# A change to a kernel

A Trainium2 kernel in raw Bass. Each change is traced through the code before it is run; then its result is given, and at the end why.

## The inputs

From the reference program:

~~~python
D_MODEL = 1024
BATCH = 1
SEQ = 256
DEPTH = 1
D_MIX = D_MODEL
RWKV_WIDTH = D_MIX // 2
RWKV_HEAD_DIM = 64
RWKV_HEADS = RWKV_WIDTH // RWKV_HEAD_DIM
DECAY_LORA = 64
ICLR_LORA = 64
GATE_LORA = 128
GLA_V_WIDTH = D_MIX - RWKV_WIDTH
GLA_HEADS = 4
GLA_DV = GLA_V_WIDTH // GLA_HEADS
GLA_DK = GLA_DV // 2
GLA_K_WIDTH = GLA_HEADS * GLA_DK
GLA_GATE_LORA = 16
GLA_TAU = 16.0
GLA_CHUNK = 16
N_GROUPS = 4
EXPERTS_PER_GROUP = 8
N_EXPERTS = N_GROUPS * EXPERTS_PER_GROUP
TOP_K = 2
D_EXPERT = 512
MOE_BLOCK = 128
RMS_EPS = 1e-6
RWKV_GN_EPS = 64e-5
RWKV_SPLITS = (RWKV_WIDTH, RWKV_WIDTH, RWKV_WIDTH, DECAY_LORA, DECAY_LORA, ICLR_LORA, ICLR_LORA, GATE_LORA)
GLA_SPLITS = (GLA_K_WIDTH, GLA_K_WIDTH, GLA_V_WIDTH, GLA_GATE_LORA, GLA_GATE_LORA, GLA_V_WIDTH)
RWKV_COLS = sum(RWKV_SPLITS)
D_IN_PROJ = RWKV_COLS + sum(GLA_SPLITS)
DEPTH_2 = 2
N_EVEN = (DEPTH_2 + 1) // 2
N_ODD = DEPTH_2 // 2
Q_BLOCK = 128
EPS = 1e-6
SB_HEADS = 8
SB_HEAD_DIM = 64
MLA_HEADS = 8
def setup_inputs(seed=0):
    out = dict(first_inputs(seed))
    for name, value in second_inputs(seed + 1).items():
        if name != "x":
            out[name + "_2"] = value
    return out
def setup_inputs(seed=0):
    import zlib
    import numpy as np
    out = dict(_drawn_inputs(seed))
    spreads = {}
    factors = {'rw_ln_b': 4.122,
     'moe_b_coarse': 3.5,
     'moe_b_fine': 3.016,
     'att_q_latent_norm_2': 5.425,
     'att_kv_latent_norm_2': 3.754,
     'att_q_norm_2': 3.385,
     'att_k_norm_2': 4.162,
     'ssm_norm_2': 42.958,
     'ssm_a_re_2': 200.0,
     'dffn_norm_2': 5.68,
     'moe_norm_2': 4.348,
     'ssm_a_im_2': 2.9,
     'ssm_log_dt_2': 2.913,
     'ssm_b_re_2': 2.863,
     'ssm_b_im_2': 3.255,
     'ssm_c_re_2': 2.995,
     'ssm_c_im_2': 2.827}
    for name, (base, spread) in spreads.items():
        noise = np.random.default_rng([zlib.crc32(name.encode()), seed]).standard_normal(out[name].shape)
        drawn = base * np.exp(spread * noise) if base else spread * noise
        out[name] = jnp.asarray(drawn.astype(out[name].dtype))
    for name, factor in factors.items():
        out[name] = (out[name] * factor).astype(out[name].dtype)
    return out
~~~

## The kernel

This version passes the check below. Parts that the changes do not touch are left out, as marked.

~~~python
from contextlib import ExitStack
import numpy as np
import concourse.bass as bass
from concourse import mybir
F32 = mybir.dt.float32
ALU = mybir.AluOpType
ACT = mybir.ActivationFunctionType
AXX = mybir.AxisListType.X
P = 128
T = 256
TT = T // P
D = 1024
KT = D // P
CH = 64
NCH = T // CH
HD = 64
NH = 8
HP = NH // 2
NLEV = 6
DIRS = 2
W = NH * HD
EXPM = float(np.exp(np.float32(-0.5)))
EPS = 1e-6
GN_EPS = 64e-5
RW_COLS = 1920
GL_Q = RW_COLS
GL_V = GL_Q + 512
GL_GATE = GL_V + 512
GL_OG = GL_GATE + 32
AT_V = 1024
AT_CQ = 1536
AT_KR = AT_CQ + 256 + 128
MR, MN, MQK = 32, 64, 96
N_E1, F1 = 32, 512
N_E2, F2 = 8, 3584
FC = 512
NFC = F2 // FC
CAP = P
HALF = CAP // 2
PAR = {}
# ... lines 41 to 46 left out
NPAR = _n
ROW = {}
# ... lines 49 to 53 left out
NROW = _n
def constants():
# ... lines 56 to 71 left out
    k["reset"] = np.concatenate([np.tile(t % CH != 0, (P, 1)), np.tile(t % CH != CH - 1, (P, 1))], 1)
    k["iota"] = np.tile(np.arange(CAP), (P, 1))
# ... lines 74 to 84 left out
CONST_COLS = {n: a.shape[1] for n, a in constants().items()}
# ... lines 86 to 90 left out
NCONST = _n
class Ring:
    def __init__(self, banks, filled, emptied, stages):
        self.banks, self.filled, self.emptied = banks, filled, emptied
        self.at, n = {}, 0
        for name, count in stages:
            self.at[name] = n
            n += count
        self.total = n
    def bank(self, n):
        return self.banks[n % 4]
    def claim(self, pe, n):
        if n >= 4:
            pe.wait_ge(self.emptied, n - 3)
        return self.banks[n % 4]
    def take(self, eng, n):
        eng.wait_ge(self.filled, n + 1)
        return self.banks[n % 4]
    def landed(self, eng, n):
        eng.wait_ge(self.emptied, n + 1)
class Own:
    def __init__(self, eng, sem):
        self.eng, self.sem, self.n = eng, sem, 0
    def __call__(self, ins):
        ins.then_inc(self.sem, 1)
        self.n += 1
        return self.n
    def settle(self):
        if self.n:
            self.eng.wait_ge(self.sem, self.n)
def block_kernel(nc, a, out):
    ctx = ExitStack()
    with ctx:
        def sb(name, shape, dt=F32, stack=None):
            return (stack or ctx).enter_context(nc.sbuf_tensor(name, shape, dt))
        def sem(name):
            return ctx.enter_context(nc.semaphore(name))
# ... lines 128 to 135 left out
        def pcol(name, i=0, n=1):
            o = PAR[name][0] + i
            return par[:, o:o + n]
        def row(name):
            o, n = ROW[name]
            return rows[:, o:o + n]
        def cst(name, i=0, n=None):
            o, m = C0[name]
            n = m if n is None else n
            return con[:, o + i * n:o + i * n + n]
        ident = cst("ident")
        psum = [ctx.enter_context(nc.psum_tensor(f"ps{i}", [P, 512], F32)) for i in range(8)]
# ... lines 148 to 183 left out
        AR = sb("AR", [P, 4, TT, 2, P], stack=rw)
        BK = sb("BK", [P, 2, 4, T], stack=rw)
        BKh = sb("BKh", [P, 2, 4, T], stack=rw)
        BKt = sb("BKt", [P, 2, W], stack=rw)
        AM = sb("AM", [P, NH, P], stack=rw)
        LN = sb("LN", [P, NH, 2, P], stack=rw)
        MQ = sb("MQ", [P, NH, 2, P], stack=rw)
        L1 = sb("L1", [P, NH, P], stack=rw)
        X = sca[:, 0, :].rearrange("p (h c) -> p h c", h=NH)
        XT = sca[:, 1, :].rearrange("p (h c) -> p h c", h=NH)
        WM = sca[:, 2, :].rearrange("p (h c) -> p h c", h=NH)
        TAM = L1
        Rf = sb("Rf", [P, TT, 4, P], stack=rw)
        GT = sb("GT", [P, NCH, 4, HD], stack=rw)
        Hc = sb("Hc", [P, NCH, 4, HD], stack=rw)
        S = sb("S", [P, NCH, 4, HD], stack=rw)
# ... lines 200 to 249 left out
        over = sb("over", [P, 1], mybir.dt.int32, stack=ffn)
        sel = sb("sel", [P, 2, TT, CAP], stack=ffn)
        selT = sb("selT", [CAP, T], stack=ffn)
        xgT = sb("xgT", [P, 2, KT, CAP], stack=ffn)
        sgx = sb("sgx", [CAP, FC], stack=ffn)
        hsb = sb("hsb", [CAP, FC], stack=ffn)
        hTs = sb("hTs", [P, 4, CAP], stack=ffn)
        yacc = sb("yacc", [CAP, D], stack=ffn)
        ffn.close()
# ... lines 259 to 298 left out
        route_known = sem("route_known")
        gu_read = sem("gu_read")
        down_read = sem("down_read")
        s5_arg = sem("s5_arg")
        s5_val = sem("s5_val")
        s5_mat = sem("s5_mat")
        s5_h = sem("s5_h")
        y_sum = sem("y_sum")
        y_gelu = sem("y_gelu")
        glu_sig = sem("glu_sig")
        out_ready = sem("out_ready")
        out_done = sem("out_done")
        inv_items = 4 + 4 + 2 + (NLEV - 1) * 2 + (NLEV - 2) * 2 + (NLEV - 1) * 2 + 4
        V = Ring(psum[0:4], v_filled, v_emptied, [
            ("ln1", 4), ("gl_z", 2)]
            + [(f"gl{d}_{n}", c) for d in range(DIRS) for n, c in (("q", 2), ("h", 2), ("y", 2))]
            + [("rw_p", 8), ("kk", 2)]
            + [(f"rw{d}_{n}", c) for d in range(DIRS) for n, c in (("t0", inv_items), ("t1", inv_items), ("s", 2), ("y", 2))]
            + [("bonus", 1), ("gate", 2), ("mixT", 4), ("wout", 4), ("ln2", 4), ("route1", 1), ("rank1", 1),
               ("att", 4), ("lat", 2), ("q_up", 4), ("kv_up", 4), ("heads", 3 * NH), ("wout2", 4),
               ("dffn", 4), ("ffn", 4 * NFC), ("ssm", 4), ("u", 2), ("s5", 24), ("glu", 4),
               ("moe", 4), ("route2", 1), ("rank2", 1)])
        S_ = Ring(psum[4:8], s_filled, s_emptied, [
            ("gl_qk", 2), ("gl_v", 2), ("gl_g", 1), ("gl_og", 2), ("gl0_kt", 1), ("gl1_kt", 1),
            ("vt", 2)]
            + [(f"rw{d}_{n}", c) for d in range(DIRS) for n, c in (("lora", 4), ("t0", 8), ("t1", 8))]
            + [("lat", 2), ("sqk", 4), ("sv", 2), ("headsT", 8)]
            + [("pair", 4 * HP)]
            + [("ffn", 4 * NFC), ("glu", 4)])
        class Experts:
            def __init__(self, name, count, nfc, used, last_s, twos=None):
                self.name, self.count, self.nfc, self.used, self.last_s = name, count, nfc, used, last_s
                self.twos = twos
                self.pair = name == "twos"
                self.hid_filled, self.hid_emptied = sem(name + "_hid_filled"), sem(name + "_hid_emptied")
                self.out_filled, self.out_emptied = sem(name + "_out_filled"), sem(name + "_out_emptied")
                self.dense_silu = sem(name + "_dense_silu")
                self.x_filled, self.x_emptied = sem(name + "_x_filled"), sem(name + "_x_emptied")
                self.y_filled, self.y_emptied = sem(name + "_y_filled"), sem(name + "_y_emptied")
                self.z_filled, self.z_emptied = sem(name + "_z_filled"), sem(name + "_z_emptied")
                self.silu, self.sel_ready = sem(name + "_silu"), sem(name + "_sel_ready")
                self.sel_weighted = sem(name + "_sel_weighted")
                full = self.items(False, False)
                self.len = len(full)
                self.first_len = self.len - 1
                self.back = {n: i - self.len for i, n in enumerate(full)}
            def items(self, first, last):
                out = []
                for c in range(self.nfc):
                    out += [f"gate{c}"] + [f"hT{c}"] * (not (first and c == 0)) + [f"up{c}"]
                    if c == self.nfc - 1 and not last:
                        out += ["ga", "gb"]
                    if c == min(1, self.nfc - 1):
                        out += ["selT"]
                return out
            def walk(self, eng, expert):
                expert(0, 0, 2, True, False)
                base = 2 + self.first_len
                with eng.Fori(0, self.count // 2 - 1) as i:
                    expert(i, 1, base + 2 * self.len * i, False, False)
                    expert(i, 2, base + 2 * self.len * i + self.len, False, False)
                i = self.count // 2 - 1
                expert(i, 1, base + 2 * self.len * i, False, True)
                return base + 2 * self.len * i + self.len - 2
            def phase(self, k, first):
                return 2 if first else (2 + self.first_len + (self.len if k == 2 else 0)) % 4
        loads, uses = {}, [0] * 6
        def use(name, i):
            uses[i] += 1
            loads[name] = (i, uses[i])
        for n, i in (("g0", 0), ("g1", 1), ("g2", 2), ("g3", 0), ("r0", 1), ("r1", 2), ("r2", 0), ("r3", 1),
                     ("o0", 2), ("o1", 0)):
            use(n, i)
        moe1_use = list(uses)
        uses = [u + N_E1 // 2 for u in uses]
        for n, i in (("a3", 0), ("a0", 1), ("a1", 2), ("a2", 3), ("p0", 4), ("p1", 5)):
            use(n, i)
        ffn_use = list(uses)
        for u in range(NFC):
            for j in range(3):
                use(f"f{u}_{j}", 3 * (u % 2) + j)
        for n, i in (("s0", 3), ("s1", 4), ("s2", 5)):
            use(n, i)
        moe2_use = list(uses)
        moe1_twos = Experts("twos", N_E1 // 2, 1, moe1_use, S_.at["rw1_t1"] + 7)
        moe1 = Experts("moe1", N_E1, 1, moe1_use, S_.at["rw1_t1"] + 7, moe1_twos)
        moe2 = Experts("moe2", N_E2, NFC, moe2_use, S_.at["glu"] + 3)
# ... lines 386 to 398 left out
        def scores_item(kind, h):
            return V.at["heads"] + 3 * h + ("stick", "latent", "sums").index(kind)
        def pair_item(kind, hp):
            return S_.at["pair"] + 4 * hp + ("turned0", "turned1", "stick", "latent").index(kind)
        def s5_item(kind, i):
            return V.at["s5"] + (2 * i + max(i - 1, 0) if kind == "in" else (23 if i == 7 else 3 * i + 4))
        def arrived(eng, name):
            i, n = loads[name]
            eng.wait_ge(slot_in[i], 16 * n)
            return slot[i]
        win = a["w_in"][0].rearrange("(t p) n -> p t n", p=P)
        ROOTS = ["ln1", "gla", "kk", "gn", "ln2", "lnf", "att", "lat", "heads", "dffn", "ssm", "moe"]
        NORMS = ["ln1", "ln2", "att", "dffn", "ssm", "moe"]
        block = ctx.enter_context(nc.Block())
        @block.sync
        def _(sp):
            def load(name, src, ring=None, item=None):
                if isinstance(ring, Ring):
                    sp.wait_ge(ring.filled, item + 1)
                elif ring is not None:
                    sp.wait_ge(ring, item)
                i, n = loads[name]
                sp.dma_start(slot[i][:, 0:src.shape[1], 0:src.shape[2]], src).then_inc(slot_in[i], 16)
# ... lines 422 to 441 left out
            def unit(parity, gate, up, down, vwait, swait):
                s = 3 * parity
                if vwait is not None:
                    sp.wait_ge(gu_read, vwait)
                sp.dma_start(slot[s][:], gate.rearrange("(t p) n -> p t n", p=P)).then_inc(slot_in[s], 16)
                sp.dma_start(slot[s + 1][:], up.rearrange("(t p) n -> p t n", p=P)).then_inc(slot_in[s + 1], 16)
                if swait is not None:
                    sp.wait_ge(down_read, swait)
                sp.dma_start(slot[s + 2][:].rearrange("p a b -> p (a b)").rearrange("p (t n) -> p t n", t=4),
                             down.rearrange("(t p) n -> p t n", p=P)).then_inc(slot_in[s + 2], 16)
# ... lines 452 to 455 left out
            def pair_of_units(experts_, free):
                for part in range(3):
                    if free is not None and part != 1:
                        sp.wait_ge(down_read if part else gu_read, free)
                    for m, e in enumerate(experts_):
                        w = (g1, u1, d1)[part][bass.ds(e, 1), :, :].rearrange("o k n -> (o k) n") \
                            if free is not None else (g1, u1, d1)[part][e]
                        o = slot[3 * m + part]
                        if part == 2:
# ... lines 465 to 471 left out
            aw = a["att_w_in_2"][0].rearrange("(t p) n -> p t n", p=P)
            load("a3", aw[:, :, 1536:1952], gu_read, N_E1)
            load("a0", aw[:, :, 0:512])
            load("a1", aw[:, :, 512:1024], down_read, N_E1)
# ... lines 476 to 483 left out
            for u in range(NFC):
# ... lines 485 to 495 left out
                unit(u % 2, fg[:, c], fu[:, c], fd[c, :], vw, sw)
            load("s0", a["ssm_w_in_2"][0].rearrange("(t p) n -> p t n", p=P), gu_read, N_E1 + NFC - 1)
            glu = a["ssm_w_glu_2"][0].rearrange("(t p) n -> p t n", p=P)
            for n, k in (("s1", 0), ("s2", 1)):
# ... lines 500 to 521 left out
        def _(pe):
            def mm(o, l, r, start=True, stop=True):
                return nc.tensor.matmul(o, l, r, start=start, stop=stop)
            def turn(n):
                for j in range(4):
                    b = V.claim(pe, n + j)
                    for k in range(2):
                        for t in range(TT):
                            c = (2 * j + k) * P
                            last = nc.tensor.transpose(b[:, k * T + t * P:k * T + t * P + P],
                                                       xn[:, t, c:c + P], ident)
                    last.then_inc(V.filled, 1)
            def project_T(o, w, c, width=P):
                for k in range(KT):
                    last = mm(o, w[:, k, c:c + width], hT[:, k, :], k == 0, k == KT - 1)
                return last
            def project(o, w, t, c, n):
                for k in range(KT):
                    last = mm(o, hT[:, k, t * P:t * P + P], w[:, k, c:c + n], k == 0, k == KT - 1)
                return last
# ... lines 542 to 777 left out
            pe.wait_ge(mixed, 2)
            turn(V.at["mixT"])
            V.landed(pe, V.at["mixT"] + 3)
            def out_proj(names, n):
                for c, name in enumerate(names):
                    w = arrived(pe, name)
                    for t in range(TT):
                        project(V.claim(pe, n + 2 * c + t)[:, :], w, t, 0, 512).then_inc(V.filled, 1)
            out_proj(("o0", "o1"), V.at["wout"])
            def expert(parity, loaded, hid, out_, vn, sn):
                vf, ve, vp = hid
                sf, se, sp_ = out_
                gate, up, down = slot[3 * parity:3 * parity + 3]
                down = down[:].rearrange("p a b -> p (a b)").rearrange("p (t n) -> p t n", t=4)
                pe.wait_ge(slot_in[3 * parity], 16 * loaded[0])
                pe.wait_ge(slot_in[3 * parity + 1], 16 * loaded[1])
                for f in range(4):
                    pe.wait_ge(ve, vn + f - 3)
                    b = V.bank(vp + f)
                    project_T(b[:, 0:T], gate, f * P)
                    project_T(b[:, T:2 * T], up, f * P).then_inc(vf, 1)
                pe.wait_ge(slot_in[3 * parity + 2], 16 * loaded[2])
                pe.wait_ge(ve, vn + 4)
                for t in range(TT):
                    for c in range(2):
                        pe.wait_ge(se, sn + 2 * t + c - 3)
                        b = S_.bank(sp_ + 2 * t + c)
                        for f in range(4):
                            last = mm(b[:, :], hact[:, parity, f, t * P:t * P + P],
                                      down[:, f, c * 512:c * 512 + 512], f == 0, f == 3)
                        last.then_inc(sf, 1)
            def dense(x):
                with pe.Fori(0, x.count * x.nfc // 2) as i:
                    for s in range(2):
                        k = [x.used[3 * s + j] + i + 1 for j in range(3)]
                        expert(s, k, (x.hid_filled, x.hid_emptied, 0), (x.out_filled, x.out_emptied, 0),
                               8 * i + 4 * s + 4, 8 * i + 4 * s + 4)
            def gathered(x):
                columns = [(m, slice(m * HALF, m * HALF + HALF)) for m in range(2)] if x.pair else [(0, slice(0, CAP))]
                def hidden(bank, b, half, parity, arrived_):
                    js = (half, 3 + half) if x.pair else (3 * parity + half,)
                    for j, count in zip(js, arrived_):
                        pe.wait_ge(slot_in[j], 16 * count)
                    for q in range(KT):
                        for m, c_ in columns:
                            last = mm(psum[bank % 4][c_, :], xgT[:, b, q, c_], slot[js[m]][:, q, :], q == 0, q == KT - 1)
                    last.then_inc(x.x_filled, 1)
                def gather(n, b, bank):
                    for j in range(2):
                        if n is not None:
                            pe.wait_ge(x.x_emptied, n + j - 3)
                        o = psum[(bank + j) % 4]
                        for k in range(4):
                            c = (4 * j + k) * P
                            for t in range(TT):
                                last = mm(o[:, k * CAP:k * CAP + CAP], xn[:, t, c:c + P], sel[:, b, t, :],
                                          t == 0, t == 1)
                        last.then_inc(x.x_filled, 1)
                def turn_hidden(n, bank, up_item):
                    pe.wait_ge(x.x_emptied, up_item + 1)
                    o = psum[bank % 4]
                    for f in range(4):
                        last = nc.tensor.transpose(o[:, f * CAP:f * CAP + CAP], hsb[:, f * P:f * P + P], ident)
                    last.then_inc(x.x_filled, 1)
                def down_proj(n, c, parity, arrived_, before):
                    js = (2, 5) if x.pair else (3 * parity + 2,)
                    w = [slot[j][:].rearrange("p a b -> p (a b)").rearrange("p (t n) -> p t n", t=4) for j in js]
                    for j, count in zip(js, arrived_):
                        pe.wait_ge(slot_in[j], 16 * count)
                    pe.wait_ge(x.x_emptied, n + 1)
                    if c == 0 and before is not None:
                        pe.wait_ge(x.y_emptied, 2 * before + 2)
                    for h in range(2):
                        for f in range(4):
                            for m, c_ in columns:
                                last = mm(psum[4 + h][c_, :], hTs[:, f, c_], w[m][:, f, h * 512:h * 512 + 512],
                                          c == 0 and f == 0, c == x.nfc - 1 and f == 3)
                        if c == x.nfc - 1:
                            last.then_inc(x.y_filled, 1)
                def scatter(e):
                    pe.wait_ge(x.y_emptied, 2 * e + 4)
                    for j in range(4):
                        pe.wait_ge(x.z_emptied, 4 * e + j + 1)
                        t, c = j // 2, j % 2
                        mm(psum[6 + j % 2][:, :], selT[:, t * P:t * P + P],
                           yacc[:, c * 512:c * 512 + 512]).then_inc(x.z_filled, 1)
                def loaded(i, k, c, j):
                    if x.pair:
                        return [x.used[3 * m + j] + 2 * i + k + 1 for m in range(2)]
                    u = k * x.nfc + c
                    return [x.used[3 * (u % 2) + j] + x.nfc * i + u // 2 + 1]
                def one(i, k, base, first, last):
                    at = {n: j for j, n in enumerate(x.items(first, last))}
                    ph = x.phase(k, first)
                    b = k % 2
                    e = 2 * i + k
                    for c in range(x.nfc):
                        par = (k * x.nfc + c) % 2
                        n = base + at[f"gate{c}"]
                        if c == 0:
                            pe.wait_ge(x.x_emptied, 2 if first else base + x.back["gb"] + 1)
                        if not (first and c == 0):
                            pe.wait_ge(x.x_emptied, n - 3)
                        hidden(ph + at[f"gate{c}"], b, 0, par, loaded(i, k, c, 0))
                        if f"hT{c}" in at:
                            n = base + at[f"hT{c}"]
                            pe.wait_ge(x.x_emptied, n - 3)
                            turn_hidden(n, ph + at[f"hT{c}"],
                                        base + (at[f"up{c - 1}"] if c else x.back[f"up{x.nfc - 1}"]))
                        n = base + at[f"up{c}"]
                        if not (first and c == 0):
                            pe.wait_ge(x.x_emptied, n - 3)
                        hidden(ph + at[f"up{c}"], b, 1, par, loaded(i, k, c, 1))
                        if f"hT{c}" in at:
                            ki, cc = (k, c - 1) if c else (k - 1, x.nfc - 1)
                            down_proj(base + at[f"hT{c}"], cc, 1 - par,
                                      loaded(i, ki, cc, 2), (e if c else e - 1) if not first else None)
                        if c == x.nfc - 1 and not last:
                            pe.wait_ge(x.sel_ready, e + 2)
                            gather(base + at["ga"], 1 - b, ph + at["ga"])
                        if c == min(1, x.nfc - 1):
                            if not first:
                                scatter(e - 1)
                            pe.wait_ge(x.x_emptied, base + at["selT"] - 3)
                            if x.pair:
                                pe.wait_ge(x.sel_weighted, e + 1)
                            o = psum[(ph + at["selT"]) % 4]
                            for t in range(TT):
                                r = nc.tensor.transpose(o[:, t * P:t * P + P], sel[:, b, t, :], ident)
                            r.then_inc(x.x_filled, 1)
                pe.wait_ge(x.sel_ready, 1)
                gather(None, 0, 0)
                n = x.walk(pe, one)
                pe.wait_ge(x.x_emptied, n - 3)
                up_item = n - len(x.items(False, True)) + x.items(False, True).index(f"up{x.nfc - 1}")
                turn_hidden(n, x.phase(1, False) + len(x.items(False, True)), up_item)
                i = x.count // 2 - 1
                down_proj(n, x.nfc - 1, (x.nfc + x.nfc - 1) % 2, loaded(i, 1, x.nfc - 1, 2), x.count - 1)
                scatter(x.count - 1)
            def experts(x, rank_item):
                pe.wait_ge(ranked, 1 if x is moe1 else 2)
                b = V.claim(pe, rank_item)
                n = x.count
                mm(b[:, 0:n], cst("before"), msk[:, 0, 0:n])
                mm(b[:, n:2 * n], cst("before"), msk[:, 1, 0:n], True, False)
                mm(b[:, n:2 * n], cst("ones"), msk[:, 0, 0:n], False, True)
                mm(b[:, 2 * n:3 * n], cst("ones"), msk[:, 0, 0:n], True, False)
                mm(b[:, 2 * n:3 * n], cst("ones"), msk[:, 1, 0:n], False, True).then_inc(V.filled, 1)
                V.landed(pe, rank_item)
                S_.landed(pe, x.last_s)
                either(pe, x, dense, gathered)
            pe.wait_ge(normed, 2)
            turn(V.at["ln2"])
            V.landed(pe, V.at["ln2"] + 3)
            pe.wait_ge(router_in, 16)
            b = V.claim(pe, V.at["route1"])
            for t in range(TT):
                last = project(b[:, t * 36:t * 36 + 36], wr, t, 0, 36)
            last.then_inc(V.filled, 1)
            experts(moe1, V.at["rank1"])
            pe.wait_ge(normed, 3)
            turn(V.at["att"])
            V.landed(pe, V.at["att"] + 3)
            w = arrived(pe, "a3")
            for t in range(TT):
                project(S_.claim(pe, S_.at["lat"] + t)[:, 0:416], w, t, 0, 416).then_inc(S_.filled, 1)
            for i in range(2):
                w = arrived(pe, f"a{i}")
                for j in range(2):
                    b = S_.claim(pe, S_.at["sqk"] + 2 * i + j)
                    for k in range(2):
                        last = project_T(b[:, k * T:k * T + T], w, (2 * j + k) * P)
                    last.then_inc(S_.filled, 1)
            pe.wait_ge(lat_ready, 1)
            for j in range(2):
                b = V.claim(pe, V.at["lat"] + j)
                for k in range(2 - j):
                    for t in range(TT):
                        c = (2 * j + k) * P
                        last = nc.tensor.transpose(b[:, k * T + t * P:k * T + t * P + P], lat[:, t, c:c + P], ident)
                last.then_inc(V.filled, 1)
            V.landed(pe, V.at["lat"] + 1)
# ... lines 960 to 974 left out
            pe.wait_ge(heads_ready, 1)
            for i, src in enumerate((qh, kh)):
                for j in range(4):
                    b = S_.claim(pe, S_.at["headsT"] + 4 * i + j)
                    for k in range(2):
                        for t in range(TT):
                            last = nc.tensor.transpose(b[0:MQK, k * T + t * P:k * T + t * P + P],
                                                       src[:, t, 2 * j + k, :], ident)
                    last.then_inc(S_.filled, 1)
            def scores(h):
                o, hp = 64 * (h % 2), h // 2
                b = V.claim(pe, scores_item("stick", h))
                mm(b[:, 0:T], sqkT[o:o + 64, 4 + hp, 0:P], sqkT[o:o + 64, hp, :])
                mm(b[:, T:T + P], sqkT[o:o + 64, 4 + hp, P:T], sqkT[o:o + 64, hp, P:T]).then_inc(V.filled, 1)
                b = V.claim(pe, scores_item("latent", h))
                mm(b[:, 0:P], qhT[:, h, 0:P], khT[:, h, 0:P])
                mm(b[:, P:3 * P], qhT[:, h, P:T], khT[:, h, :]).then_inc(V.filled, 1)
            S_.landed(pe, S_.at["headsT"] + 7)
            scores(0)
            for h in range(NH):
# ... lines 995 to 997 left out
                mm(b[:, 0:P], cst("after"), lf[:, 0:P])
                mm(b[:, P:T], cst("after"), lf[:, P:T], True, False)
                mm(b[:, P:T], cst("ones"), lf[:, T:T + P], False, True)
                mm(b[:, T:T + P], cst("after"), lf[:, T:T + P]).then_inc(V.filled, 1)
                if h + 1 < NH:
# ... lines 1003 to 1005 left out
                for k in range(3):
                    last = nc.tensor.transpose(b[:, k * P:k * P + P], mp[:, k * P:k * P + P], ident)
                last.then_inc(S_.filled, 1)
                if h % 2 == 0:
                    pair = S_.claim(pe, pair_item("stick", hp))
                pe.wait_ge(w_ready, h + 1)
                mm(pair[o:o + 64, 0:T], sV[:, 0, h * 64:h * 64 + 64], wT[:, 0:T], True, False)
                last = mm(pair[o:o + 64, P:T], sV[:, 1, h * 64:h * 64 + 64], wT[:, T:T + P], False, True)
                if h % 2 == 0:
                    last.then_inc(w_read, 1)
# ... lines 1016 to 1019 left out
                for k in range(2):
                    o = 64 * k
                    src = pTt[:, k, :]
                    mm(b[o:o + 64, 0:T], mV[:, 0, h - 1 + k, :], src[:, 0:T], True, False)
                    last = mm(b[o:o + 64, P:T], mV[:, 1, h - 1 + k, :], src[:, T:T + P], False, True)
                last.then_inc(S_.filled, 1)
            S_.landed(pe, pair_item("latent", HP - 1))
            out_proj(("p0", "p1"), V.at["wout2"])
            pe.wait_ge(normed, 4)
            turn(V.at["dffn"])
            V.landed(pe, V.at["dffn"] + 3)
            for u in range(NFC):
# ... lines 1032 to 1034 left out
            pe.wait_ge(normed, 5)
            turn(V.at["ssm"])
            V.landed(pe, V.at["ssm"] + 3)
            w = arrived(pe, "s0")
# ... lines 1039 to 1045 left out
            def s5_in(i):
                for m in range(2):
                    j = 2 * i + m
                    o = 32 * (j % 4)
                    b = V.claim(pe, s5_item("in", i) + m)
                    for k in range(2):
                        last = mm(b[:, k * T:k * T + T], bT[o:o + 32, j // 4, k, :], uT[o:o + 32, j // 4, :])
                    last.then_inc(V.filled, 1)
# ... lines 1054 to 1056 left out
            for i in range(8):
                pe.wait_ge(s5_h, i + 1)
                b = V.claim(pe, s5_item("out", i))
                for m in range(2):
                    j = 2 * i + m
                    o = 32 * (j % 4)
                    mm(b[o:o + 32, 0:T], cT[:, j, 0, :], hst[:, m, 0, :], True, False)
                    last = mm(b[o:o + 32, 0:T], cT[:, j, 1, :], hst[:, m, 1, :], False, True)
                last.then_inc(V.filled, 1)
# ... lines 1066 to 1090 left out
        def _(act):
            own = Own(act, act_own)
            def f(o, i, func, bias=0.0, scale=1.0, **k):
                return nc.scalar.activation(o, i, func, bias=bias, scale=scale, **k)
            def root(name, o, i):
                act.wait_ge(meansq, ROOTS.index(name) + 1)
                f(o, i, ACT.Sqrt).then_inc(rooted, 1)
            def empty(n, *moves):
                b = S_.take(act, n)
                for o, pick, scale in moves:
                    last = f(o, pick(b), ACT.Copy, scale=scale)
                last.then_inc(S_.emptied, 1)
# ... lines 1103 to 1167 left out
            root("gn", st[:, 64:80], st[:, 48:64])
            def gates(phase, n, credit, filled, emptied, done):
                for h in range(4):
                    act.wait_ge(filled, n + h + 1)
                    act.wait_ge(emptied, n + h - 1 + credit)
                    b = V.bank(phase + h)
                    f(sg[:, h % 2, :], b[:, 0:T], ACT.Silu).then_inc(done, 1)
            def dense(x):
                with act.Fori(0, x.count * x.nfc) as i:
                    gates(0, 4 * i, 4, x.hid_filled, x.hid_emptied, x.dense_silu)
            def gathered(x):
                def one(i, k, base, first, last):
                    at = {n: j for j, n in enumerate(x.items(first, last))}
                    ph = x.phase(k, first)
                    for c in range(x.nfc):
                        act.wait_ge(x.x_filled, base + at[f"gate{c}"] + 1)
                        if not (first and c == 0):
                            up = at[f"up{c - 1}"] if c else x.back[f"up{x.nfc - 1}"]
                            act.wait_ge(x.x_emptied, base + up + 1)
                        f(sgx[:, :], psum[(ph + at[f"gate{c}"]) % 4][:, :], ACT.Silu).then_inc(x.silu, 1)
                x.walk(act, one)
            root("ln2", st[:, 4:6], st[:, 2:4])
# ... lines 1190 to 1210 left out
            def soft(h):
                act.wait_ge(z_ready, h + 1)
                own(f(za[:, 1, :], za[:, 0, :], ACT.Abs))
                own.settle()
                own(f(za[:, 1, :], za[:, 1, :], ACT.Exp, scale=-1.0))
                own.settle()
                f(za[:, 1, :], za[:, 1, :], ACT.Ln, bias=1.0).then_inc(z_soft, 1)
            def probabilities(h):
                act.wait_ge(maxed, h + 1)
                for q, c in enumerate((slice(0, P), slice(P, 3 * P))):
                    last = f(mp[:, c], mz[:, c], ACT.Exp, bias=st[:, 24 + q:25 + q], scale=MQK ** -0.5,
                             accum_out=st[:, 26 + q:27 + q])
                last.then_inc(p_exp, 1)
# ... lines 1224 to 1264 left out
        def _(dve):
            own = Own(dve, dve_own)
            vec = nc.vector
            def tt(o, x, y, op):
                return vec.tensor_tensor(o, x, y, op)
            def ts(o, x, s1, op0, s2=None, op1=None):
                return vec.tensor_scalar(o, x, s1, s2, op0, op1) if op1 is not None else \
                    vec.tensor_scalar(o, x, s1, None, op0)
            def stt_(o, x, s, y, op0, op1):
                return vec.scalar_tensor_tensor(out=o, in0=x, scalar=s, in1=y, op0=op0, op1=op1)
            def do(ins):
                own(ins)
                own.settle()
            def signal(ins, s, value):
                ins.then_inc(s, 1)
                dve.wait_ge(s, value)
            def flat(x):
                return x.rearrange("p a b -> p (a b)")
            def spread(col, n):
                return col.unsqueeze(2).to_broadcast([col.shape[0], col.shape[1], n])
            def tiled(x, n):
                return x.unsqueeze(1).to_broadcast([x.shape[0], n, x.shape[1]])
            def rooted_(name):
                dve.wait_ge(rooted, ROOTS.index(name) + 1)
            def mean_square(name, i, o, n, eps):
                signal(ts(o, i, 1.0 / n, ALU.mult, eps, ALU.add), meansq, ROOTS.index(name) + 1)
# ... lines 1291 to 1306 left out
            def turned(n, gain=None):
                for j in range(4):
                    b = V.take(dve, n + j)
                    for k in range(2):
                        c = 2 * j + k
                        if gain:
                            last = ts(hT[:, c, :], b[:, k * T:k * T + T], pcol(gain, c), ALU.mult)
                        else:
                            last = vec.tensor_copy(hT[:, c, :], b[:, k * T:k * T + T])
                    last.then_inc(V.emptied, 1)
            def add_out(n):
                for c in range(2):
                    for t in range(TT):
                        b = V.take(dve, n + 2 * c + t)
                        o = x_sb[:, t, c * 512:c * 512 + 512]
                        tt(o, b[:, :], o, ALU.add).then_inc(V.emptied, 1)
                V.landed(dve, n + 3)
# ... lines 1324 to 1574 left out
            def top_two(k, n, t, group):
                do(ts(wexp[:, t, 0:n], wexp[:, t, 0:n], st[:, 20 + t:21 + t], ALU.mult))
                do(stt_(wexp[:, t, 0:n], lm[:, t, 0:n], top[:, t, 1:2], wexp[:, t, 0:n], ALU.is_ge, ALU.mult))
# ... lines 1578 to 1594 left out
            for t in range(TT):
                top_two(0, 32, t, True)
            def unit(hid, out_, n, sn, credit, silus, parity, weight):
                vf, ve, vp, done = hid
                sf, se, sp_ = out_
                for f in range(4):
                    dve.wait_ge(vf, n + f + 1)
                    dve.wait_ge(done, silus + f + 1)
                    b = V.bank(vp + f)
                    tt(hact[:, parity, f, :], b[:, T:2 * T], sg[:, f % 2, :], ALU.mult).then_inc(ve, 1)
                dve.sem_inc(gu_read, 1)
                dve.wait_ge(se, sn + credit)
                for t in range(TT):
                    for c in range(2):
                        dve.wait_ge(sf, sn + 2 * t + c + 1)
                        b = S_.bank(sp_ + 2 * t + c)
                        o = x_sb[:, t, c * 512:c * 512 + 512]
                        stt_(o, b[:, :], weight(t), o, ALU.mult, ALU.add).then_inc(se, 1)
                dve.sem_inc(down_read, 1)
            def dense(x):
                dve.sem_inc(x.hid_emptied, 4)
                dve.sem_inc(x.out_emptied, 4)
                with dve.Fori(0, x.count * x.nfc // 2) as i:
                    for s in range(2):
                        u = 2 * i + s
                        e = u // x.nfc if x.nfc > 1 else u
                        unit((x.hid_filled, x.hid_emptied, 0, x.dense_silu), (x.out_filled, x.out_emptied, 0),
                             4 * u, 4 * u, 4, 4 * u, s, lambda t: wexp[:, t, bass.ds(e, 1)])
                dve.wait_ge(x.out_emptied, 4 + 4 * x.count * x.nfc)
            def gathered(x):
                gain = "moe" if x is moe2 else "ln2"
                each = 2 if x.pair else 1
                def choose(e, b):
                    for t in range(TT):
                        for m in range(each):
                            n_ = CAP // each
                            ins = ts(sel[:, b, t, m * n_:m * n_ + n_], cst("iota")[:, 0:n_],
                                     rank[:, t, bass.ds(each * e + m, 1)], ALU.is_equal)
                    ins.then_inc(x.sel_ready, 1)
                def weigh(e, b):
                    dve.wait_ge(x.sel_ready, e + 1)
                    for t in range(TT):
                        for m in range(2):
                            o = sel[:, b, t, m * HALF:m * HALF + HALF]
                            ins = ts(o, o, wexp[:, t, bass.ds(2 * e + m, 1)], ALU.mult)
                    ins.then_inc(x.sel_weighted, 1)
                def take(n):
                    dve.wait_ge(x.x_filled, n + 1)
                def places(n, bank, b):
                    for j in range(2):
                        take(n + j)
                        for k in range(4):
                            c = 4 * j + k
                            ins = ts(xgT[:, b, c, :], psum[(bank + j) % 4][:, k * CAP:k * CAP + CAP], pcol(gain, c),
                                     ALU.mult)
                        ins.then_inc(x.x_emptied, 1)
                def outputs(e):
                    for h in range(2):
                        dve.wait_ge(x.y_filled, 2 * e + h + 1)
                        vec.tensor_copy(yacc[:, h * 512:h * 512 + 512], psum[4 + h][:, :]).then_inc(x.y_emptied, 1)
                    dve.sem_inc(down_read, 2 if x.pair else min(2, x.nfc))
                def add(e):
                    dve.wait_ge(x.z_emptied, 4 * e + 2)
                    for j in range(4):
                        t, c = j // 2, j % 2
                        dve.wait_ge(x.z_filled, 4 * e + j + 1)
                        o = x_sb[:, t, c * 512:c * 512 + 512]
                        if x.pair:
                            ins = tt(o, psum[6 + j % 2][:, :], o, ALU.add)
                        else:
                            ins = stt_(o, psum[6 + j % 2][:, :], wexp[:, t, bass.ds(e, 1)], o, ALU.mult, ALU.add)
                        ins.then_inc(x.z_emptied, 1)
                def one(i, k, base, first, last):
                    at = {n: j for j, n in enumerate(x.items(first, last))}
                    ph = x.phase(k, first)
                    b = k % 2
                    e = 2 * i + k
                    if x.pair:
                        weigh(e, b)
                    if not last:
                        choose(e + 1, 1 - b)
                    for c in range(x.nfc):
                        dve.wait_ge(x.silu, x.nfc * e + c + 1)
                        dve.sem_inc(x.x_emptied, 1)
                        if f"hT{c}" in at:
                            take(base + at[f"hT{c}"])
                            vec.tensor_copy(hTs[:, :, :].rearrange("p a b -> p (a b)"),
                                            psum[(ph + at[f"hT{c}"]) % 4][:, :]).then_inc(x.x_emptied, 1)
                            if c >= 2:
                                dve.sem_inc(down_read, 1)
                        take(base + at[f"up{c}"])
                        tt(hsb[:, :], psum[(ph + at[f"up{c}"]) % 4][:, :], sgx[:, :], ALU.mult).then_inc(x.x_emptied, 1)
                        dve.sem_inc(gu_read, each)
                        if c == 0 and not first:
                            outputs(e - 1)
                        if c == x.nfc - 1 and not last:
                            places(base + at["ga"], ph + at["ga"], 1 - b)
                        if c == min(1, x.nfc - 1):
                            if not first:
                                add(e - 1)
                            take(base + at["selT"])
                            vec.tensor_copy(selT[:, :], psum[(ph + at["selT"]) % 4][:, 0:T]).then_inc(x.x_emptied, 1)
                dve.sem_inc(x.y_emptied, 2)
                dve.sem_inc(x.z_emptied, 2)
                choose(0, 0)
                places(0, 0, 0)
                n = x.walk(dve, one)
                take(n)
                vec.tensor_copy(hTs[:, :, :].rearrange("p a b -> p (a b)"),
                                psum[(x.phase(1, False) + len(x.items(False, True))) % 4][:, :]).then_inc(x.x_emptied, 1)
                outputs(x.count - 1)
                add(x.count - 1)
                dve.wait_ge(x.z_emptied, 4 * x.count + 2)
            def ranks(k, x, item):
                n = x.count
                own.settle()
                for t in range(TT):
                    do(ts(msk[:, t, 0:n], lm[:, t, 0:n], top[:, t, 1:2], ALU.is_ge))
                signal(vec.memset(st[:, 92:93], 0.0), ranked, k)
                b = V.take(dve, item)
                own(vec.tensor_reduce(cnt[:, 0:1], b[:, 2 * n:3 * n], AXX, ALU.max))
                stt_(rank[:, :, 0:n], b[:, 0:2 * n].rearrange("p (t e) -> p t e", t=TT), 1.0, msk[:, :, 0:n],
                     ALU.add, ALU.mult).then_inc(V.emptied, 1)
                V.landed(dve, item)
                own.settle()
                do(ts(rank[:, :, 0:n], rank[:, :, 0:n], -1.0, ALU.add))
                do(ts(cnt[:, 1:2], cnt[:, 0:1], HALF + 0.5, ALU.is_ge))
                signal(stt_(over[:, :], cnt[:, 0:1], CAP + 0.5, cnt[:, 1:2], ALU.is_ge, ALU.add), route_known, k)
            ranks(1, moe1, V.at["rank1"])
            either(dve, moe1, dense, gathered)
            norm("lnf", x_sb)
            signal(tt(x_sb[:, :, :], x_sb[:, :, :], tiled(row("lnf"), TT), ALU.mult), mixed, 3)
            norm("att")
            turned(V.at["att"], "att")
            S_.landed(dve, S_.at["lat"] + 1)
            for t in range(TT):
                for i, (lo, n) in enumerate(((0, 256), (256, 128))):
                    own(vec.tensor_tensor_reduce(out=sqr[:, lo:lo + n], in0=lat[:, t, lo:lo + n],
                                                 in1=lat[:, t, lo:lo + n], scale=1.0 / n, scalar=0.0, op0=ALU.mult,
                                                 op1=ALU.add, accum_out=st[:, 8 + 2 * t + i:9 + 2 * t + i]))
                own.settle()
            mean_square("lat", st[:, 8:12], st[:, 16:20], 1, EPS)
            rooted_("lat")
            do(vec.reciprocal(st[:, 20:24], st[:, 20:24]))
            for t in range(TT):
                for i, (lo, n) in enumerate(((0, 256), (256, 128))):
                    x = lat[:, t, lo:lo + n]
                    do(ts(x, x, st[:, 20 + 2 * t + i:21 + 2 * t + i], ALU.mult))
# ... lines 1743 to 1765 left out
            sqh = sqr[:, :].rearrange("p (h c) -> p h c", h=NH)
            for i, x in enumerate((qh, kh)):
                for t in range(TT):
                    do(tt(sqh, x[:, t], x[:, t], ALU.mult))
# ... lines 1770 to 1775 left out
            rpv = [rp[:, i, :].rearrange("p (h c) -> p h c", h=NH) for i in range(3)]
            for i, x in enumerate((qh, kh)):
                for t in range(TT):
                    do(tt(x[:, t], x[:, t], spread(stt[:, 2 * i + t, :], MQK), ALU.mult))
# ... lines 1780 to 1791 left out
            def edge(x):
                return x.rearrange("p (a b) -> p a b", a=3)[:, 0::2, :]
            def stick_scores(h):
                b = V.take(dve, scores_item("stick", h))
                vec.tensor_copy(za[:, 0, :], b[:, 0:3 * P]).then_inc(V.emptied, 1)
                V.landed(dve, scores_item("stick", h))
                signal(vec.memset(st[:, 91:92], 0.0), z_ready, h + 1)
            def latent_max(h):
                b = V.take(dve, scores_item("latent", h))
                own(tt(edge(mz), edge(b[:, 0:3 * P]), tiled(cst("causal"), 2), ALU.add))
                own.settle()
                vec.tensor_copy(mz[:, P:2 * P], b[:, P:2 * P]).then_inc(V.emptied, 1)
                V.landed(dve, scores_item("latent", h))
                own(vec.tensor_reduce(st[:, 22:23], mz[:, 0:P], AXX, ALU.max))
                do(vec.tensor_reduce(st[:, 23:24], mz[:, P:3 * P], AXX, ALU.max))
                if h:
                    dve.wait_ge(S_.filled, pair_item(f"turned{(h - 1) % 2}", (h - 1) // 2) + 1)
                signal(ts(st[:, 24:26], st[:, 22:24], -(MQK ** -0.5), ALU.mult), maxed, h + 1)
# ... lines 1810 to 1815 left out
                signal(tt(edge(lf), edge(lf), tiled(cst("before"), 2), ALU.mult), fails, h + 1)
# ... lines 1817 to 1834 left out
                signal(tt(edge(wT), edge(wT), tiled(cst("before"), 2), ALU.mult), w_ready, h + 1)
# ... lines 1836 to 1888 left out
            def s5_table(n, j0, jn):
                c, s = spread(q(14)[:, j0:j0 + jn], n), spread(q(15)[:, j0:j0 + jn], n)
                re, mi = rot[:, 0, j0:j0 + jn, 0:n], rot[:, 1, j0:j0 + jn, 0:n]
                ra, rb = rot[:, 0, j0:j0 + jn, n:2 * n], rot[:, 1, j0:j0 + jn, n:2 * n]
                ta, tb = rtm[:, 0, :, 0:n], rtm[:, 1, :, 0:n]
                own(tt(ta, mi, s, ALU.mult))
                own(tt(tb, mi, c, ALU.mult))
                own(tt(ra, re, c, ALU.mult))
                own(tt(rb, re, s, ALU.mult))
                own.settle()
                own(tt(ra, ra, ta, ALU.subtract))
                do(tt(rb, rb, tb, ALU.add))
# ... lines 1901 to 1992 left out
_RAW = ["x", "w_in", "rw_g2", "w_out", "moe_w_gate", "moe_w_up", "moe_w_down", "att_w_in_2", "att_w_q_up_2",
# ... lines 1994 to 2026 left out
def kernel(**inputs):
# ... lines 2028 to 2033 left out
    for name, v in given.items():
        arrays[f"in_{name}"] = v = np.ascontiguousarray(v)
        aps[name] = nc.dram_tensor(f"in_{name}", v.shape, mybir.dt.from_np(v.dtype), kind="ExternalInput").ap()
    out = nc.dram_tensor("out", (1, T, D), F32, kind="ExternalOutput").ap()
# ... lines 2038 to 2041 left out
~~~

## The check

Each version is built for the chip and then run in the instruction-level simulator with its race detector on. The run must end, and the outputs must be finite and agree with the reference within bounds. A version can fail by a data race, a semaphore race, a deadlock, NaN or inf, wrong values, a read of memory that it has not written, or a refusal by the build. The simulator fills memory that was never written with NaN and refuses most reads of bytes that still belong to an earlier tile.

## Change 1, to the kernel above

~~~diff
--- before.py
+++ after.py
@@ -340,9 +340,11 @@
                 self.sel_weighted = sem(name + "_sel_weighted")
                 full = self.items(False, False)
                 self.len = len(full)
-                self.first_len = self.len - 1
+                self.first_len = len(self.items(True, False))
                 self.back = {n: i - self.len for i, n in enumerate(full)}
             def items(self, first, last):
+                if self.pair:
+                    return ["gate0", "up0"] + ["ga", "gb"] * (not last) + ["hT0", "selT"]
                 out = []
                 for c in range(self.nfc):
                     out += [f"gate{c}"] + [f"hT{c}"] * (not (first and c == 0)) + [f"up{c}"]
@@ -899,14 +901,38 @@
                             if not first:
                                 scatter(e - 1)
                             pe.wait_ge(x.x_emptied, base + at["selT"] - 3)
-                            if x.pair:
-                                pe.wait_ge(x.sel_weighted, e + 1)
                             o = psum[(ph + at["selT"]) % 4]
                             for t in range(TT):
                                 r = nc.tensor.transpose(o[:, t * P:t * P + P], sel[:, b, t, :], ident)
                             r.then_inc(x.x_filled, 1)
+                def one_pair(i, k, base, first, last):
+                    at = {n: j for j, n in enumerate(x.items(first, last))}
+                    ph, b, e = x.phase(k, first), k % 2, 2 * i + k
+                    pe.wait_ge(x.x_emptied, base)
+                    hidden(ph + at["gate0"], b, 0, 0, loaded(i, k, 0, 0))
+                    if not first:
+                        scatter(e - 1)
+                        pe.wait_ge(x.x_emptied, base + at["up0"] - 3)
+                    hidden(ph + at["up0"], b, 1, 0, loaded(i, k, 0, 1))
+                    if not last:
+                        pe.wait_ge(x.sel_ready, e + 2)
+                        gather(base + at["ga"], 1 - b, ph + at["ga"])
+                    n = base + at["hT0"]
+                    pe.wait_ge(x.x_emptied, n - 3)
+                    turn_hidden(n, ph + at["hT0"], base + at["up0"])
+                    down_proj(n, 0, 0, loaded(i, k, 0, 2), None if first else e)
+                    pe.wait_ge(x.x_emptied, base + at["selT"] - 3)
+                    pe.wait_ge(x.sel_weighted, e + 1)
+                    o = psum[(ph + at["selT"]) % 4]
+                    for t in range(TT):
+                        r = nc.tensor.transpose(o[:, t * P:t * P + P], sel[:, b, t, :], ident)
+                    r.then_inc(x.x_filled, 1)
                 pe.wait_ge(x.sel_ready, 1)
                 gather(None, 0, 0)
+                if x.pair:
+                    pe.wait_ge(x.x_emptied, x.walk(pe, one_pair))
+                    scatter(x.count - 1)
+                    return
                 n = x.walk(pe, one)
                 pe.wait_ge(x.x_emptied, n - 3)
                 up_item = n - len(x.items(False, True)) + x.items(False, True).index(f"up{x.nfc - 1}")
@@ -1669,8 +1695,6 @@
                     ph = x.phase(k, first)
                     b = k % 2
                     e = 2 * i + k
-                    if x.pair:
-                        weigh(e, b)
                     if not last:
                         choose(e + 1, 1 - b)
                     for c in range(x.nfc):
@@ -1694,10 +1718,38 @@
                                 add(e - 1)
                             take(base + at["selT"])
                             vec.tensor_copy(selT[:, :], psum[(ph + at["selT"]) % 4][:, 0:T]).then_inc(x.x_emptied, 1)
+                def turn(n, bank):
+                    take(n)
+                    vec.tensor_copy(hTs[:, :, :].rearrange("p a b -> p (a b)"),
+                                    psum[bank % 4][:, :]).then_inc(x.x_emptied, 1)
+                def one_pair(i, k, base, first, last):
+                    at = {n: j for j, n in enumerate(x.items(first, last))}
+                    ph, b, e = x.phase(k, first), k % 2, 2 * i + k
+                    weigh(e, b)
+                    if not last:
+                        choose(e + 1, 1 - b)
+                    dve.wait_ge(x.silu, e + 1)
+                    dve.sem_inc(x.x_emptied, 1)
+                    if not first:
+                        add(e - 1)
+                    take(base + at["up0"])
+                    tt(hsb[:, :], psum[(ph + at["up0"]) % 4][:, :], sgx[:, :], ALU.mult).then_inc(x.x_emptied, 1)
+                    dve.sem_inc(gu_read, 2)
+                    if not last:
+                        places(base + at["ga"], ph + at["ga"], 1 - b)
+                    turn(base + at["hT0"], ph + at["hT0"])
+                    outputs(e)
+                    take(base + at["selT"])
+                    vec.tensor_copy(selT[:, :], psum[(ph + at["selT"]) % 4][:, 0:T]).then_inc(x.x_emptied, 1)
                 dve.sem_inc(x.y_emptied, 2)
                 dve.sem_inc(x.z_emptied, 2)
                 choose(0, 0)
                 places(0, 0, 0)
+                if x.pair:
+                    x.walk(dve, one_pair)
+                    add(x.count - 1)
+                    dve.wait_ge(x.z_emptied, 4 * x.count + 2)
+                    return
                 n = x.walk(dve, one)
                 take(n)
                 vec.tensor_copy(hTs[:, :, :].rearrange("p a b -> p (a b)"),
~~~

### Trace

1. The hunks in order.
- `Experts`: `first_len` becomes `len(self.items(True, False))`. For pairs, `items` returns `gate0, up0, [ga, gb], hT0, selT`.
- PE: the `sel_weighted` wait leaves `one`. New `one_pair` touches banks 0-3 (x ring), 4-5 (y), 6-7 (z), `hsb`, `hTs`, `selT`, `yacc`, `sel`, `xgT` and the slots. The pair tail becomes a wait on the walk's return, then `scatter`.
- DVE: `weigh` leaves `one`. New `turn` and `one_pair` touch the same buffers except the slots, plus `sgx`, `x_sb`, `wexp`, `rank`, `gu_read` and `down_read`. The pair tail becomes `add` and a wait.
- ACT and SP are unchanged, but ACT's `one` uses the new indices.

2. Numbering. A full pair list has 6 items and the last has 4. `first_len` = 6, where it was 5. `walk` with count 16 gives expert 0 at base 2. The loop runs i = 0..6 with bases 8+12i and 14+12i, and the last expert, e=15, is at base 92. The return is 8+84+6-2 = 96, and the last items are 92..95, so 96 is the total. `phase` gives 2 for first, (2+6)%4 = 0 for k=1, and 14%4 = 2 for k=2. These match 2, 8, 14 and 92 modulo 4. A trip adds 12 items, a multiple of 4, so static banks stay right.

3. Do the other two classes shift? For `moe1` (nfc 1) the first list lacks `hT0`: 5 of 6. For `moe2` it lacks only `hT0` as well, since `first and c == 0` drops one item. `self.pair` is set before `items` is called. Both keep `len - 1`.

4. Order of increments on `x_emptied`. DVE performs `sem_inc` (gate), the `hsb` multiply (up), two in `places`, `turn` (hT0), then the `selT` copy. That is exactly list order. Could the sequencer's `sem_inc` overtake the previous `selT` copy and stand in for it? PE issues the gate only after `pe.wait_ge(x.x_emptied, base)`, ACT's `silu` follows that gate, and DVE's increment follows `dve.wait_ge(x.silu, e + 1)`. Expert 0 waits for 2, expert 1 for 8, expert 15 for 92. Every earlier increment has landed before the sequencer's one, so no substitution is possible.

5. Bank reuse in 0-3, expert 1 (base 8).
- gate: item 8, bank 0; all eight earlier items are emptied.
- up: item 9, bank 1, wait 6, already covered by the wait for 8.
- ga, gb: items 10 and 11, banks 2 and 3; their old users 6 and 7 are emptied.
- hT0: item 12, bank 0; `turn_hidden` waits for `up_item + 1` = 10, so ACT's read of gate 8 is over.
- selT: item 13, bank 1, wait 10, so the DVE read of up 9 is over.

Expert 0 uses banks 2, 3, 0, 1, 2, 3. Its gathers are items 4 and 5; `gather` waits for 1 and 2, met by the `places` of items 0 and 1. Its up in bank 3 follows `V.landed(pe, rank_item)`. Expert 15: gate 92 bank 0, up 93 bank 1, hT0 94 bank 2 (last used by item 90), selT 95 bank 3 (item 91), both emptied by the opening wait. No bank collision appears.

6. ACT. `x.back["up0"]` is now 1-6 = -5, so ACT waits for `x_emptied` >= base-4. The previous up is item base-5. For base 8 this is item 3 and value 4. Hence `sgx` is overwritten only after the earlier multiply has completed. The gate bank index is `ph + 0` in both places.

7. `hsb` and `hTs`. PE transposes `hsb` after the up item is emptied. DVE's next `hsb` write follows its own `take` of hT0, so that transpose has finished. `down_proj(n, 0, 0, ...)` waits for `n + 1`, the completed `hTs` copy. The next `turn` follows `outputs(e)`, which waited for `y_filled` 2e+1 and 2e+2, so both halves of the down product have stopped reading `hTs`.

8. y banks. Passing `e` as `before` makes PE wait for `y_emptied` >= 2e+2. The initial 2 plus two for each of experts 0..e-1 gives exactly 2e+2: banks 4 and 5 have been read out. Expert 0 has `None`; `S_.landed(pe, x.last_s)` covers the former readers. `scatter(e)` needs 2e+4, meaning both copies of expert e. For e=15 that is 34 = 2+32.

9. `yacc` and `selT`. Is `yacc` overwritten by `outputs(e)` while `scatter(e-1)` reads it? DVE ran `add(e - 1)` earlier in the trip and waited for all four `z_filled` values. The same waits protect `selT` before its new copy. For the read, `scatter(e-1)` comes after the wait for base, which includes the previous selT item. The tail waits for 96, so item 95 is copied before `scatter(15)`.

10. `sel`. `weigh(e, b)` changes the selection in place. The gather needing it unweighted was taken by `places` in trip e-1, or before the walk for e=0. `choose(e + 1, 1 - b)` overwrites the buffer whose transpose for e-1 was taken at the end of trip e-1. PE's transpose has `pe.wait_ge(x.sel_weighted, e + 1)`. The removed wait and call therefore both have a place in the pair routines. `xgT[1-b]` was last read by up(e-1), taken before the new `places`.

11. Slots. `loaded(i, k, 0, 2)` is `used + 2i+k+1` for slots 2 and 5, the count for expert e; the down product now belongs to the same trip. DVE increments `gu_read` by 2 after taking up, and `down_read` by 2 after both `y_filled` waits: 32 of each, matching the later waits for `N_E1`. `pair_of_units` is partly left out. Its printed waits use one `free` for gates and down weights, and `down_read` now comes earlier in the cycle than before, with the same count. The completion semaphore must reach its full 16 per load; each slot's next load is issued only after its reader finished, so loads on one semaphore do not mix.

12. Deadlock. One trip on both sides, e=1. PE: gate, `scatter(0)`, up, gather, turn, down, selT. DVE: `weigh`, `choose`, silu wait, `add(0)`, up, `places`, `turn`, `outputs(1)`, selT. `scatter(0)` at j=2 needs `z_emptied` 3; the initial 2 plus add j=0 gives it, and DVE reaches that after silu, which depends only on the gate. `gather` needs `sel_ready` 3, issued earlier by `choose(2, 0)`. Down needs hT0 emptied, besides its loaded weights and `y_emptied` 4, which `outputs(0)` gave in the trip before. No wait refers forward. At e=15, `scatter` asks z 61..64, and 62 exists before the final `add`; j=2 and j=3 follow its first two increments. DVE's last wait is 66 = 2+64.

13. Same-engine and legality checks. `add(e-1)` waits for `z_emptied` 4(e-1)+2, so the read-modify-write of `x_sb` is ordered by completion. Repeated writes of `yacc`, `hTs`, `selT` and `hsb` are separated by a PE reader whose result DVE waits for. The new copies are FP32 from PSUM on VectorE with 512 columns, within one bank, as the PSUM page allows. `turn` in the DVE block shadows nothing used there. No new memory is allocated.

14. Weighing. No fault was found. The riskiest new access is the reuse of the gate's bank by hT0 inside one trip, closed by `pe.wait_ge(x.x_emptied, up_item + 1)`. Next is `scatter` reading `selT` from the preceding trip, closed by `pe.wait_ge(x.x_emptied, base)`. The arithmetic only moves each down product into its own trip, so values should stay the same. The forecast is a pass; the remaining doubt lies in the omitted lines of `either` and `pair_of_units`.

Verdict before the run: it passes the check (chance of passing: 91 in 100).

### Result

The version passed the check.

## Why change 1 passed

A near version failed with a semaphore race:

~~~text
SemaphoreRace: DVE (I-8284) increments semaphore 166:twos_x_emptied from 8 to 9 and is not ordered after PE (I-10465)'s wait for it >= 8, which can be met by DVE (I-8214) (incremented it to 8) and also by this update: on hardware the wait may pass after either.
~~~

From that version to this one:

~~~diff
--- before.py
+++ after.py
@@ -909,10 +909,7 @@
                     at = {n: j for j, n in enumerate(x.items(first, last))}
                     ph, b, e = x.phase(k, first), k % 2, 2 * i + k
-                    pe.wait_ge(x.x_emptied, 2 if first else base + x.back["gb"] + 1)
-                    if not first:
-                        pe.wait_ge(x.x_emptied, base + at["gate0"] - 3)
+                    pe.wait_ge(x.x_emptied, base)
                     hidden(ph + at["gate0"], b, 0, 0, loaded(i, k, 0, 0))
                     if not first:
-                        pe.wait_ge(x.x_emptied, base)
                         scatter(e - 1)
                         pe.wait_ge(x.x_emptied, base + at["up0"] - 3)
~~~

The easiest place to break is the gate item's credit. DVE gives it with `dve.sem_inc(x.x_emptied, 1)`, a bare increment attached to no copy. The increment before it belongs to the previous trip's `selT` copy.

For expert 1 the base is 8: item 7 is that copy and item 8 is the gate. The kept line is `pe.wait_ge(x.x_emptied, base)`, ahead of `hidden(ph + at["gate0"], ...)`. The gate matmuls fill `x_filled`, ACT's Silu raises `x.silu`, and only then does DVE reach its `sem_inc`. The increment from 8 to 9 is therefore ordered after PE's wait for 8.

The near version let the gate go at 6 (`base + x.back["gb"] + 1` = 8 - 3 + 1; its other wait was 5) and waited for `base` only after issuing the gate. Silu and the `sem_inc` could then run while PE had not yet passed its wait for 8. That is the message's pair: the wait can be met by the increment to 8 (likely the `selT` copy) or by the one to 9. Had the bare increment landed first, `scatter(e - 1)` could have read `selT` before its copy finished (not run). The rule, from the message, is that a later increment must not be able to meet a wait in place of an earlier one; ordering it after the wait, as here, ensures that.

On a chip. No chip run of this version is shown, and a pass in the simulator leaves that open.

The trace in hindsight. The forecast was right. Step 4 decided it: it asked whether the sequencer's `sem_inc` could stand in for the `selT` copy, and closed that with the wait for `base` ahead of the gate. The near version's message confirms that this was the real risk. Step 13 has one false phrase, "The new copies are FP32 from PSUM on VectorE with 512 columns": the `selT` copy reads `0:T`, which is 256 columns. The recounted bases 2, 8, 14 and 92, the total 96, and the waits 34, 62 and 66 hold. Step 11 rested partly on left-out lines of `pair_of_units` for the slot reloads; the pass settles that doubt for the simulator only.

To carry over. When a trip is reordered around a counting semaphore that also takes bare `sem_inc` credits, check that each wait stands before the work that leads to the next bare increment, or that this work itself waits for the increments counted, not merely before the data it guards.
